# A change to a kernel

A Trainium2 kernel in raw Bass. Each change is traced through the code before it is run; then its result is given, and at the end why.

## The inputs

From the reference program:

~~~python
D_MODEL = 1024
BATCH = 1
SEQ = 512
DEPTH = 1
CONV_WIDTH = D_MODEL // 2
CONV_KERNEL = 31
N_HEADS = 8
HEAD_DIM = 64
ATT_WIDTH = N_HEADS * HEAD_DIM
N_BRANCH = 2
D_FF = -(-8 * D_MODEL // (3 * 256)) * 256
IN_COLS = 2 * CONV_WIDTH + 3 * ATT_WIDTH + N_BRANCH * D_MODEL
Q_BLOCK = 128
EPS = 1e-6
FOX_HEADS = 8
FOX_WIDTH = FOX_HEADS * HEAD_DIM
DIFF_HEADS = 4
DIFF_QK_DIM = 64
DIFF_V_DIM = 2 * DIFF_QK_DIM
DIFF_WIDTH = DIFF_HEADS * DIFF_V_DIM
MIX_WIDTH = FOX_WIDTH + DIFF_WIDTH
D_FF_2 = ((8 * D_MODEL + 767) // 768) * 256
BLOCK_Q = 128
NEG_INF = -1e30
SPLIT_SIZES = (
    FOX_WIDTH,
    FOX_WIDTH,
    FOX_WIDTH,
    FOX_HEADS,
    2 * DIFF_HEADS * DIFF_QK_DIM,
    2 * DIFF_HEADS * DIFF_QK_DIM,
    DIFF_WIDTH,
)
IN_WIDTH = sum(SPLIT_SIZES)
_drawn_inputs = setup_inputs
def setup_inputs(seed=0):
    out = dict(first_inputs(seed))
    for name, value in second_inputs(seed + 1).items():
        if name != "x":
            out[name + "_2"] = value
    return out
def setup_inputs(seed=0):
    import zlib
    import numpy as np
    out = dict(_drawn_inputs(seed))
    spreads = {}
    factors = {'pre_mix_g': 4.247,
     'post_mix_g': 4.002,
     'pre_ffn_g': 4.256,
     'post_ffn_g': 5.415,
     'conv_b': 4.513,
     'conv_ln_g': 7.31,
     'conv_ln_b': 7.859,
     'mix_norm_g_2': 4.346,
     'lambda_q1_2': 200.0,
     'lambda_k1_2': 4.554,
     'lambda_q2_2': 84.72,
     'lambda_k2_2': 23.272,
     'diff_norm_g_2': 24.225,
     'ffn_norm_g_2': 5.349,
     'final_norm_g_2': 23.182}
    for name, (base, spread) in spreads.items():
        noise = np.random.default_rng([zlib.crc32(name.encode()), seed]).standard_normal(out[name].shape)
        drawn = base * np.exp(spread * noise) if base else spread * noise
        out[name] = __import__('jax').numpy.asarray(drawn.astype(out[name].dtype))
    for name, factor in factors.items():
        out[name] = (out[name] * factor).astype(out[name].dtype)
    return out
~~~

## The kernel

This version passes the check below. Parts that the changes do not touch are left out, as marked.

~~~python
from contextlib import ExitStack
import concourse.bass as bass
from concourse import mybir
P = 128
D = 1024
SEQ = 512
KT = D // P
NB = SEQ // P
HEADS = 8
HD = 64
CT = 512 // P
TAPS = 31
# ... lines 13 to 17 left out
LAM_INIT = 0.2
SQRT_MAX = 1.8446742e19
MEAN_MAX = 2.65845e36
RING = 3
RAW = 3
AHEAD = 2
PANEL = 1024
# ... lines 25 to 52 left out
ITEMS, FIRST, AT, ORDER, ORDER_AT, UNIT = [], {}, [], [], [], {}
for _name, _n in STREAM:
    FIRST[_name] = len(AT)
    for _i in range(_n):
        ORDER_AT.append(len(ORDER))
        if _name in SEVENS:
            UNIT[len(AT)] = SEVENS.index(_name), _i
            ORDER.append(("unit", len(AT)))
            AT.append(None)
            continue
        AT.append(len(ITEMS))
        ORDER.append(("item", len(ITEMS)))
        ITEMS.append((_name, _i))
        for _ in range(ADA_AFTER.get((_name, _i), 0)):
# ... lines 67 to 72 stand in the diff
    ACT, ALU, AX = mybir.ActivationFunctionType, mybir.AluOpType, mybir.AxisListType
    ctx = ExitStack()
    with ctx:
        top = [(nc.sbuf_base + 63) // 64 * 64]
        def place(name, shape, dt, at=None):
            size = 2 if dt == bf16 else 4
            for s in shape[1:]:
                size *= s
            if at is None:
                at = top[0]
                top[0] += (size + 63) // 64 * 64
            assert at + size <= 229376, name
            return nc.alloc_sbuf_tensor_at(name, shape, dt, offset=at)
        K = 1024
# ... lines 87 to 92 left out
        y_ffn = place("y_ffn", [P, KT, SEQ], f32, at=h_at)
# ... lines 94 to 97 left out
        raw = [place(f"raw{i}", [P, PANEL], f32) for i in range(RAW)]
        w_hi = [place(f"w_hi{i}", [P, PANEL], f32r) for i in range(RING)]
        w_lo = [place(f"w_lo{i}", [P, PANEL], f32r) for i in range(RING)]
        cols = place("cols", [P, NCOLS], f32)
        mod = place("mod", [P, 48], f32)
        gain = place("gain", [P, 4, KT], f32)
# ... lines 104 to 111 left out
        qk_scale = place("qk_scale", [P, 2], f32)
        eps = place("eps", [P, 1], f32)
        mod_b = place("mod_b", [P, KT], f32)
        lam4 = place("lam4", [P, 4, HD], f32)
        lam_s = place("lam_s", [P, 8], f32)
        stat = place("stat", [P, 4, 3, NB], f32)
        t_at = top[0]
        t_buf = [place(f"t_buf{i}", [P, SEQ], f32) for i in range(2)]
        sq = [place(f"sq{i}", [P, SEQ], f32) for i in range(2)]
        acc = place("acc", [P, SEQ], f32)
        rstd = place("rstd", [P, SEQ], f32)
# ... lines 123 to 125 left out
        A0 = top[0]
# ... lines 127 to 152 left out
        s_lo = {n: place(f"{n}_lo", [P, HALF, TOK], f32r, at=A0 + (at + 4) * K) for n, at in S_AT.items()}
        s_f = {n: place(f"{n}_f", [P, HALF, TOK], f32, at=A0 + (at + 4) * K) for n, at in S_AT.items()}
# ... lines 155 to 160 stand in the diff
        v2_lo = place("v2_lo", [P, NB, SEQ], f32r, at=A0 + 56 * K)
        v3_hi = place("v3_hi", [P, NB, SEQ], f32r, at=A0 + 64 * K)
# ... lines 163 to 169 left out
        fc_f = place("fc_f", [P, SEQ], f32, at=A0 + 64 * K)
# ... lines 171 to 173 left out
        ps = ctx.enter_context(nc.psum_tensor("ps", [P, 8, SEQ], f32))
        def sem(name):
            return ctx.enter_context(nc.semaphore(name))
        raw_full = [sem(f"raw_full{i}") for i in range(RAW)]
        ada_in = [sem(f"ada_in{k}") for k in range(KT)]
        x_tile = [sem(f"x_tile{k}") for k in range(KT)]
        raw_used, hi_ready, panel_used, ada_dots_done = (sem("raw_used"), sem("hi_ready"), sem("panel_used"),
                                                         sem("ada_dots_done"))
        cols_in, c_in, x_again, lam_in, out_done = (sem("cols_in"), sem("c_in"), sem("x_again"),
                                                          sem("lam_in"), sem("out_done"))
# ... lines 184 to 186 left out
        sq_ready, sq_used, ms_ready, ms_log, rstd_ready = (sem("sq_ready"), sem("sq_used"), sem("ms_ready"),
                                                           sem("ms_log"), sem("rstd_ready"))
        t_ready, th_ready, h_ready, yt_ready, x_ready = (sem("t_ready"), sem("th_ready"), sem("h_ready"),
                                                         sem("yt_ready"), sem("x_ready"))
# ... lines 191 to 193 left out
        hi_of = {n: sem(f"hi_of_{n}") for n in ("qk1", "v1", "qk2", "v2", "v3", "qk3")}
        lo_of = {n: sem(f"lo_of_{n}") for n in ("qk1", "v1", "qk2", "v2", "v3", "qk3")}
# ... lines 196 to 200 left out
        out_done_of = {n: sem(f"out_done_{n}") for n in ("ffn_out1", "ffn_out2", "wout_a", "wout_b")}
# ... lines 202 to 223 left out
        flog_b, flog_ln, fc_ready = sem("flog_b"), sem("flog_ln"), sem("fc_ready")
        lam_dot, lam_exp = sem("lam_dot"), sem("lam_exp")
# ... lines 226 to 228 left out
        dn_clamp, inverse, scaled, out_ready = sem("dn_clamp"), sem("inverse"), sem("scaled"), sem("out_ready")
        def col(name, i=0, n=1):
            return cols[:, COLS[name] + i:COLS[name] + i + n]
        QK = [0, 4, 1, 5, 2, 6, 3, 7]
        QK2_AT = [0, 1, 3, 4, 5, 6, 7, 8]
        K3_AT = [8, 9, 10, 11, 4, 5, 6, 7]
        QK1_BANK = [0, 1, 2, 3, 4, 5, 6, 7]
        V1_BANK = [3, 4, 5, 6]
        GATE_BANK = [7] * 9 + [0, 1, 2, 7, 0, 1, 2]
# ... lines 238 to 244 stand in the diff
        MS_BANK = {1: 7, 2: 5, 3: 6, 4: 0, 5: 1, 6: 6, 7: 0}
        CV_MEAN, CV_VAR = 3, 4
# ... lines 247 to 250 left out
        Q_BANK = [(0, 0), (0, 128), (1, 0), (2, 0)]
# ... lines 252 to 257 left out
        def out_last(name, m):
            if m % 4 == 3:
                return panel_used, FIRST[name] + (FT * m + FT - 1) // 8 + 1
            return out_done_of[name], m - m // 4 + 1
        def half_last(name, m):
            return (panel_used, FIRST[name] + m // 2 + 1) if m % 2 else (out_done_of[name], m // 2 + 1)
# ... lines 264 to 267 left out
        def unit_part(p):
# ... lines 269 to 274 stand in the diff
        TAP_N = {cj: n for n, cj in enumerate(TAP_ORDER)}
# ... lines 276 to 316 left out
        def _(pool):
# ... lines 318 to 339 left out
            nc.gpsimd.tensor_scalar(mod_b[:], col("ada_b", KT, KT), 1.0, None, ALU.add).then_inc(mod_one, 1)
            pool.wait_ge(mod_one, 1)
            for k in range(KT):
                pool.wait_ge(ada_dots_done, 2 * k + 2)
                nc.gpsimd.tensor_scalar(gain[:, 0, k:k + 1], mod[:, KT + k:KT + k + 1], mod_b[:, k:k + 1],
                                        col("pre_mix_g", k), ALU.add, ALU.mult).then_inc(mod_ready, 1)
                nc.gpsimd.tensor_scalar(mod[:, k:k + 1], mod[:, k:k + 1], col("ada_b", k), None, ALU.add)\
                    .then_inc(mod_ready, 1)
            for n, (c, j) in enumerate(SUM_ORDER):
# ... lines 349 to 351 left out
                nc.gpsimd.tensor_tensor(conv[:, c, :], conv[:, c, :], tap_buf[n % 3][:], ALU.add).then_inc(pool_tap, 1)
            def by_seven(s):
# ... lines 354 to 356 left out
                nc.gpsimd.tensor_tensor(s_f["s1"][:], a21, a22, ALU.add).then_inc(s_made, 1)
                pool.wait_ge(s_made, 4 * s + 1)
                nc.gpsimd.tensor_tensor(s_f["s2"][:], s_f["s1"][:], a11, ALU.subtract).then_inc(s_made, 1)
                pool.wait_ge(s_made, 4 * s + 2)
# ... lines 361 to 367 stand in the diff
            nc.gpsimd.iota(pos_i[0:1, :], pattern=[[1, SEQ]], base=0, channel_multiplier=0).then_inc(consts2, 1)
# ... lines 369 to 374 left out
        def _(act):
            seq, prepared = [0], [0]
            def link(ins):
                seq[0] += 1
                ins.then_inc(act_seq, 1)
                act.wait_ge(act_seq, seq[0])
            def tables(n):
                nc.scalar.add_instruction(mybir.InstLoadActFuncSet(name=f"I-{nc.next_id()}", act_func_set_id=n))
            def prepare(name, i):
                while prepared[0] <= min(FIRST[name] + i + AHEAD, N_PANELS - 1):
                    p = prepared[0]
                    if p in UNIT:
                        src, w, made = unit_part(p)
                        act.wait_ge(t_made, made)
# ... lines 389 to 397 stand in the diff
            def square(n, buf, src):
                if n >= 2:
# ... lines 400 to 415 stand in the diff
                    else:
                        nc.scalar.activation(h_hi[:, k, :], t_buf[k % 2][:], ACT.Copy).then_inc(th_ready, 1)
                    if keep and shift_of:
                        nc.scalar.activation(h_f[:, k, :], t_buf[k % 2][:], ACT.Identity, bias=shift_of(k))\
# ... lines 420 to 425 stand in the diff
                    .then_inc(hi_of[name], 1)
            def v_tiles(name, hi, banks):
                for tt in range(NB):
                    act.wait_ge(*v_last(name, tt))
                    nc.scalar.activation(hi[:, tt, :], ps[:, banks[tt], :], ACT.Copy).then_inc(hi_of[name], 1)
            def head_out(h, hi, ready, out):
                rows = slice(HD * (h % 2), HD * (h % 2) + HD)
                act.wait_ge(ready, h + 1)
                nc.scalar.activation(hi[rows, h // 2, :], ps[rows, 6, :], ACT.Copy).then_inc(out, 1)
# ... lines 435 to 442 left out
            for k in range(KT):
                prepare("glu", k - AHEAD)
                act.wait_ge(mod_ready, 2 * k + 2)
                act.wait_ge(t_ready, k + 1)
                nc.scalar.activation(h_hi[:, k, :], t_buf[k % 2][:], ACT.Identity, bias=mod[:, k:k + 1])\
                    .then_inc(th_ready, 1)
# ... lines 449 to 456 left out
            def first_taps():
                act.wait_ge(u_ready, CT)
                for c in range(2, CT):
                    nc.scalar.activation(conv[:, c, :], u_pad[:, c, 0:SEQ], ACT.Identity,
                                         scale=col("conv_w", c * TAPS), bias=col("conv_b", c)).then_inc(tap_prod, 1)
            def products(n):
                for c, j in SUM_ORDER[tapped[0]:tapped[0] + n]:
                    if tapped[0] >= 3:
                        act.wait_ge(pool_tap, tapped[0] - 2)
                    nc.scalar.activation(tap_buf[tapped[0] % 3][:], u_pad[:, c, j:j + SEQ], ACT.Copy,
                                         scale=col("conv_w", c * TAPS + j)).then_inc(tap_prod, 1)
# ... lines 468 to 573 left out
            def ffn_in(s):
# ... lines 575 to 608 left out
                for j in range(BY_SEVEN):
# ... lines 610 to 640 left out
                    nc.scalar.activation(t_buf[j % 2][:, 0:TOK], t_buf[j % 2][:, 0:TOK], ACT.Silu).then_inc(part_silu, 1)
# ... lines 642 to 648 left out
                prepare(out, 2 - AHEAD)
                for m in range(11, FT):
                    split(m)
            def out1_last(m):
                for i in range(FT * m // 8, FT * (m + 1) // 8):
                    prepare("ffn_out1", i)
# ... lines 655 to 681 stand in the diff
                    w = P * (qb + 1)
                    act.wait_ge(s_max, NB * n + max(qb + 1, 2))
# ... lines 684 to 689 left out
                    nc.scalar.activation(prob_of(n)[:, Q_AT[qb]:Q_AT[qb] + w], ps[:, bank, at:at + w], ACT.Exp,
                                         bias=stat[:, n % 4, 0, qb:qb + 1],
                                         accum_out=stat[:, n % 4, 1, qb:qb + 1]).then_inc(s_exp, 1)
            def transposed(n):
# ... lines 694 to 696 left out
                for c, lo, up in BY_KEY:
                    nc.scalar.activation(pt_hi[:, lo:up], ps[:, 3 + c, 0:up - lo], ACT.Copy).then_inc(pt_hi_s, 1)
# ... lines 699 to 704 left out
            v_tiles("v2", v2_hi, V2_BANK)
# ... lines 706 to 774 left out
        def _(dve):
            seq, taken, fed = [0], [0], [0]
            def link(ins):
                seq[0] += 1
                ins.then_inc(dve_seq, 1)
                dve.wait_ge(dve_seq, seq[0])
            def feed(name, i):
                upto = ORDER_AT[min(FIRST[name] + i + AHEAD, N_PANELS - 1)]
                while taken[0] <= upto:
                    kind, q = ORDER[taken[0]]
                    what, j = ITEMS[q] if kind == "item" else (kind, 0)
# ... lines 786 to 792 stand in the diff
                        nc.vector.scalar_tensor_tensor(out=raw[q % RAW][:], in0=raw[q % RAW][:], scalar=1.0,
                                                       in1=c_all[:], op0=ALU.mult, op1=ALU.mult,
                                                       accum_out=mod[:, j:j + 1]).then_inc(raw_used, 1)
# ... lines 796 to 802 stand in the diff
                n = 4 * BY_SEVEN * s + 4 * j
                dve.wait_ge(quad_in[j % 2], 32 * (s * ((BY_SEVEN + 1 - j % 2) // 2) + j // 2 + 1))
                nc.vector.tensor_tensor(quad(j, 1), quad(j, 5), quad(j, 2), ALU.subtract).then_inc(t_made, 1)
                dve.wait_ge(t_made, n + 1)
                nc.vector.tensor_tensor(quad(j, 4), quad(j, 6), quad(j, 1), ALU.subtract).then_inc(t_made, 1)
            def second_sums(s, j):
                n = 4 * BY_SEVEN * s + 4 * j
# ... lines 810 to 818 stand in the diff
                                                       op1=ALU.subtract).then_inc(h_ready, 1)
                    else:
                        nc.vector.tensor_tensor(h_lo[:, k, :], t_buf[k % 2][:], h_hi[:, k, :].bitcast(f32),
                                                ALU.subtract).then_inc(h_ready, 1)
# ... lines 823 to 836 stand in the diff
                    nc.vector.tensor_tensor(x[:, k, :], x[:, k, :], t_buf[k % 2][:], ALU.add).then_inc(x_ready, 1)
                dve.wait_ge(rstd_ready, n_root)
                for k in range(KT):
                    if k >= 2:
                        dve.wait_ge(x_ready, KT * n + k - 1)
                    nc.vector.scalar_tensor_tensor(out=t_buf[k % 2][:], in0=y[:, k, :], scalar=gain_of(k),
                                                   in1=rstd[:], op0=ALU.mult, op1=ALU.mult).then_inc(yt_ready, 1)
# ... lines 844 to 854 stand in the diff
                    if j == 0:
                        ins = nc.vector.tensor_scalar(conv[:, c, :], src, col("conv_w", c * TAPS), col("conv_b", c),
                                                      ALU.mult, ALU.add)
                    else:
                        dve.wait_ge(tap, TAP_N[c, j - 1] + 1)
                        ins = nc.vector.scalar_tensor_tensor(out=conv[:, c, :], in0=src,
                                                             scalar=col("conv_w", c * TAPS + j), in1=conv[:, c, :],
                                                             op0=ALU.mult, op1=ALU.add)
                    ins.then_inc(tap, 1)
                fed[0] = min(fed[0] + n, len(TAP_ORDER))
            def qk_lo_tile(name, i, bank, to, j, hi, lo, n):
                dve.wait_ge(hi_of[name], n)
                nc.vector.scalar_tensor_tensor(out=lo[:, to, :], in0=ps[:, bank, :], scalar=qk_scale[:, j:j + 1],
                                               in1=hi[:, to, :].bitcast(f32), op0=ALU.mult, op1=ALU.subtract)\
                    .then_inc(lo_of[name], 1)
            def v_tiles(name, hi, lo, banks):
                for tt in range(NB):
                    dve.wait_ge(hi_of[name], tt + 1)
                    nc.vector.tensor_tensor(lo[:, tt, :], ps[:, banks[tt], :], hi[:, tt, :].bitcast(f32),
                                            ALU.subtract).then_inc(lo_of[name], 1)
# ... lines 875 to 1005 left out
            def ffn_in(s):
# ... lines 1007 to 1086 left out
                feed(out, 2 - AHEAD)
                for n in range(11, FT):
                    split_lo(n)
            ffn_in(0)
            for m in range(KT):
                for i in range(22 * m // 8, 22 * (m + 1) // 8):
                    feed("ffn_out1", i)
                add_square(3 * KT + m)
            dve.wait_ge(raw_used, AT[FIRST["ffn_out1"] + 11])
# ... lines 1096 to 1112 stand in the diff
                nc.vector.tensor_copy(pos_f[:], pos_i[:]).then_inc(sel_ready, 1)
                dve.wait_ge(sel_ready, 2)
# ... lines 1115 to 1117 left out
                for h in range(DH):
                    nc.vector.tensor_scalar(slope[:, h, :], ones_d[:], D * 2.0 ** (-8.0 * (h + 1) / DH), None,
# ... lines 1120 to 1129 stand in the diff
                link(nc.vector.tensor_tensor(sq[0][0:32, :], acc[0:32, :], fc_hl[0:32, :].bitcast(f32), ALU.subtract))
# ... lines 1131 to 1144 stand in the diff
                    dve.wait_ge(p_ready, weights_of(n - 4))
                for qb in range(NB):
                    bank, at = Q_BANK[qb]
                    dve.wait_ge(s_done, NB * n + max(qb + 1, 2))
                    nc.vector.tensor_reduce(stat[:, n % 4, 0, qb:qb + 1], ps[:, bank, at:at + P * (qb + 1)],
                                            AX.X, ALU.max, negate=True).then_inc(s_max, 1)
            def fox_norm(n):
                dve.wait_ge(s_exp, NB * (n + 1))
                link(nc.vector.reciprocal(stat[:, n % 4, 2, :], stat[:, n % 4, 1, :]))
# ... lines 1154 to 1158 left out
            def low(n):
                for c, lo, up in BY_KEY:
                    dve.wait_ge(pt_hi_s, 3 * n + c + 1)
                    ins = nc.vector.tensor_tensor(pt_lo[:, lo:up], ps[:, 3 + c, 0:up - lo],
# ... lines 1163 to 1167 left out
            def combine(h):
# ... lines 1169 to 1180 left out
                for qb in range(NB):
                    a, b = Q_AT[qb], Q_AT[qb] + P * (qb + 1)
                    dve.wait_ge(scaled, NB * h + qb + 1)
                    ins = nc.vector.scalar_tensor_tensor(out=first[:, a:b], in0=first[:, a:b],
# ... lines 1185 to 1193 left out
            v_tiles("v2", v2_hi, v2_lo, V2_BANK)
# ... lines 1195 to 1290 left out
            for m in range(KT):
# ... lines 1292 to 1296 left out
                add_square(6 * KT + m)
            dve.wait_ge(rstd_ready, 7)
            for k in range(KT):
                nc.vector.scalar_tensor_tensor(out=x[:, k, :], in0=x[:, k, :], scalar=col("final_norm_g_2", k),
                                               in1=rstd[:], op0=ALU.mult, op1=ALU.mult).then_inc(out_ready, 1)
        @block.tensor
        def _(pe):
            def mul(out, w, v, start, stop, **kw):
                nc.tensor.matmul(out, w[0], v[0], start=start, stop=False, **kw)
# ... lines 1306 to 1312 stand in the diff
            def tile(name, i, bank, moving):
                halves_ready(name, i)
                for k in range(KT):
                    ins = mul(ps[:, bank, :], panel(name, i, P * k), moving(k), k == 0, k == KT - 1)
                ins.then_inc(panel_used, 1)
            def two_tiles(name, ia, ib, banks, moving, ready):
                halves_ready(name, ia)
                halves_ready(name, ib)
                for k in range(KT):
                    pe.wait_ge(*ready(k))
                    for i, bank in zip((ia, ib), banks):
                        ins = mul(ps[:, bank, :], panel(name, i, P * k), moving(k), k == 0, k == KT - 1)
                        if k == KT - 1:
                            ins.then_inc(panel_used, 1)
            def h(k):
                return h_hi[:, k, :], h_lo[:, k, :]
            def sum_over_features(n):
                pe.wait_ge(sq_used, KT * n)
                nc.tensor.matmul(ps[:, MS_BANK[n], :], ones_d[:], acc[:], start=True, stop=True).then_inc(ms_ready, 1)
            def sum_squares(n):
                for k in range(KT):
# ... lines 1334 to 1339 stand in the diff
                busy(bank, 4)
                pe.wait_ge(rstd_ready, n)
                busy(bank, 6)
            def v_product(name, banks, free):
                for b in range(4):
                    halves_ready(name, b)
                    for tt in range(NB):
                        if b == 0:
                            pe.wait_ge(*free(tt))
                        for kk in range(2):
                            k = 2 * b + kk
                            at = slice(P * tt, P * (tt + 1))
                            ins = mul(ps[:, banks[tt], :], (h_hi[:, k, at], h_lo[:, k, at]),
                                      panel(name, b, SEQ * kk, SEQ), k == 0, k == KT - 1)
                        if tt == NB - 1:
                            ins.then_inc(panel_used, 1)
                        elif b == 3:
                            ins.then_inc(v_done[name], 1)
            def busy(bank, n):
                for _ in range(n):
                    nc.tensor.matmul(ps[:, bank, 0:P], ones_d[:], ones_d[:], start=True, stop=True)
# ... lines 1361 to 1365 left out
            pe.wait_ge(rstd_ready, 1)
# ... lines 1367 to 1400 left out
            def suffix_sums(n):
                pe.wait_ge(sp_ready, n + 1)
                for kb in range(NB):
                    c, at = KEY_BANK[kb]
                    bank = 3 * (n % 2) + c
# ... lines 1406 to 1468 left out
            for m in range(KT):
# ... lines 1470 to 1484 left out
                ins.then_inc(panel_used, 1)
# ... lines 1486 to 1494 left out
            busy(1, 4)
            pe.wait_ge(rstd_ready, 2)
            busy(1, 4)
            pe.wait_ge(yt_ready, 1)
            busy(1, 4)
            sum_squares(3)
            after_sums(3, 1)
# ... lines 1502 to 1508 stand in the diff
                first, second = slice(0, TOK), slice(TOK, SEQ)
# ... lines 1510 to 1528 left out
                def last_product(j):
                    u = unit(j, 3)
                    pe.wait_ge(part_out, 4 * (pairs0 + j) + U3_OUT)
                    part(ps[:, banks_of(j)[0], first], u, 0, a22, False).then_inc(panel_used, 1)
                pe.wait_ge(prod_of[name], 2)
                for j in range(BY_SEVEN):
# ... lines 1535 to 1552 left out
                    part(ps[:, bank_c, first], u, 0, a12).then_inc(panel_used, 1)
# ... lines 1554 to 1559 left out
                    part(ps[:, bank_a, first], u, 0, s3, False).then_inc(panel_used, 1)
                last_product(BY_SEVEN - 1)
            def ffn_out(name, ins_name):
                for m in range(KT):
                    for k in range(FT):
                        i, part = (FT * m + k) // 8, (FT * m + k) % 8
                        if part == 0 or k == 0:
                            halves_ready(name, i)
# ... lines 1568 to 1571 left out
                        ins = mul(ps[:, OUT_BANK[m], :], panel(name, i, P * part),
                                  (act_hi[:, k, :], act_lo[:, k, :]), k == 0, k == FT - 1)
                        if part == 7:
# ... lines 1575 to 1581 stand in the diff
            busy(2, 4)
            pe.wait_ge(rstd_ready, 4)
# ... lines 1584 to 1597 stand in the diff
                for qb in range(NB):
                    bank, at = Q_BANK[qb]
                    if n and qb != 1:
                        pe.wait_ge(s_exp, NB * (n - 1) + max(qb + 1, 2))
                    nc.tensor.matmul(ps[:, bank, at + P * qb:at + P * (qb + 1)], ident_b[:], mask_qk[:],
                                     start=at == 0, stop=False, **free)
                for qb in range(NB):
                    bank, at = Q_BANK[qb]
# ... lines 1606 to 1612 left out
            def transpose_map(n, buf):
# ... lines 1614 to 1616 left out
                else:
                    pe.wait_ge(lo_of["v3"], NB)
# ... lines 1619 to 1627 left out
            def diff_scores(n):
                i = (n - HEADS) // 2
                pe.wait_ge(lo_of["qk3"], 5 + i)
# ... lines 1631 to 1635 left out
                cols_ = slice(P * (i // 2), P * (i // 2) + P)
                weighted_v(lambda kb: (v2_hi[:, kb, cols_], v2_lo[:, kb, cols_]), (pt_hi, pt_lo), po_done)
# ... lines 1638 to 1648 stand in the diff
            for i in range(HEADS):
                transpose_map(i, prob_of(i))
# ... lines 1651 to 1660 left out
            def mean_square(i):
                pe.wait_ge(dn_sq, i + 1)
                nc.tensor.matmul(ps[:, 6, :], ones_v[:], sq[i % 2][:], start=True, stop=True).then_inc(dn_ms, 1)
# ... lines 1664 to 1671 left out
            def fox_part(m):
                if m % 2 == 0:
                    halves_ready("wout_a", m // 2)
                pe.wait_ge(x_add["wout_a"], m) if m else pe.wait_ge(lo_of["qk3"], 8)
# ... lines 1676 to 1700 left out
            def wout_part(m, k):
                ins = mul(ps[:, WOUT_BANK[m], :], panel("wout_b", m // 2, P * (CT * (m % 2) + k)),
                          (m_hi[:, 8 + k, :], m_lo[:, 8 + k, :]), k == 0, k == CT - 1)
                if k == CT - 1:
                    ins.then_inc(panel_used if m % 2 else out_done_of["wout_b"], 1)
# ... lines 1706 to 1712 left out
            for m in range(4, KT):
                halves_ready("wout_b", m // 2)
                if m == 7:
                    pe.wait_ge(x_add["wout_b"], 1)
                for k in range(CT):
# ... lines 1718 to 1724 stand in the diff
    import numpy as np
    import concourse.bacc as bacc
# ... lines 1727 to 1729 left out
    def by_tile(w):
        w = w.reshape(w.shape[0] // P, P, -1, P).transpose(2, 0, 1, 3).reshape(-1, 8, P, P)
        return w.transpose(0, 2, 1, 3).reshape(-1, P, PANEL)
# ... lines 1733 to 1764 left out
        "ffn_out1": by_tile(ffo),
        "qk2": np.insert(by_tile(w2[:, 0:1024])[qk_order], 2, by_tile(flog), axis=0),
# ... lines 1767 to 1775 left out
    feed, t = {}, {}
# ... lines 1777 to 1785 left out
~~~

## The check

Each version is built for the chip and then run in the instruction-level simulator with its race detector on. The run must end, and the outputs must be finite and agree with the reference within bounds. A version can fail by a data race, a semaphore race, a deadlock, NaN or inf, wrong values, a read of memory that it has not written, or a refusal by the build. The simulator fills memory that was never written with NaN and refuses most reads of bytes that still belong to an earlier tile.

## Change 1, to the kernel above

~~~diff
--- before.py
+++ after.py
@@ -67,6 +67,18 @@
             ORDER.append(("item", len(ITEMS)))
             ITEMS.append(("ada", FIRST_ADA + sum(n == "ada" for n, _ in ITEMS)))
 N_PANELS = len(AT)
+ASIDE = {FIRST["qk2"] + 2: (0, FIRST["ffn_out1"] + 21), FIRST["qk2"] + 3: (1, FIRST["ffn_out1"] + 21)}
+SLOT, SLOT_FREE, _last = [], [], []
+for _p in range(N_PANELS):
+    if _p in ASIDE:
+        SLOT.append(RING + ASIDE[_p][0])
+        SLOT_FREE.append(ASIDE[_p][1])
+        continue
+    SLOT.append(len(_last) % RING)
+    SLOT_FREE.append(_last[-RING] + 1 if len(_last) >= RING else 0)
+    _last.append(_p)
+UNSCALED = 5
+U_TILES = [i for i in range(UNSCALED) if i != 2]
 assert ITEMS[-1] == ("ffn_out2", 21) and sum(n == "ada" for n, _ in ITEMS) == 48 - FIRST_ADA
 def build(nc, t):
     f32, f32r, bf16, i32 = mybir.dt.float32, mybir.dt.float32r, mybir.dt.bfloat16, mybir.dt.int32
@@ -155,6 +167,12 @@
         s_f["s3"] = place("s3_f", [P, HALF, TOK], f32, at=A0 + 24 * K)
         s_hi["s3"], s_lo["s3"] = h_hi[:, 0:HALF, TOK:SEQ], h_lo[:, 0:HALF, TOK:SEQ]
         S_ORDER = ("s1", "s2", "s4", "s3")
+        w_hi += [place(f"w_hi{RING + i}", [P, PANEL], f32r, at=A0 + 48 * K + 8 * K * i) for i in range(2)]
+        w_lo += [place(f"w_lo{RING + i}", [P, PANEL], f32r, at=A0 + 52 * K + 8 * K * i) for i in range(2)]
+        u_hi = place("u_hi", [P, KT, SEQ], f32r, at=A0 + 74 * K)
+        u_lo = [place(f"u_lo{k}", [P, SEQ], f32r, at=A0 + (16 if k < KT // 2 else 32) * K + 2 * K * k)
+                for k in range(KT)]
+        u_out = [place(f"u_out{i}", [P, SEQ], f32, at=A0 + 16 * K + 2 * K * i) for i in range(2)]
         m_hi = place("m_hi", [P, 12, SEQ], f32r, at=A0)
         m_lo = place("m_lo", [P, 12, SEQ], f32r, at=A0 + 24 * K)
         v2_hi = place("v2_hi", [P, NB, SEQ], f32r, at=A0 + 48 * K)
@@ -238,7 +256,7 @@
         MERGE_BANK = [(5, 6), (1, 2)]
         WO_BANK = [3, 4, 7, 0]
         OUT_BANK = [4, 5, 6, 7, 0, 1, 2, 3]
-        QK2_BANK = [3, 4, 5, 6, 7, 3, 4, 5, 6]
+        QK2_BANK = [3, 4, 5, 6, 7, 0, 1, 2, 3]
         V2_BANK = [7, 3, 4, 5]
         V3_BANK = [6, 7, 3, 4]
         WOUT_BANK = [0, 1, 2, 3, 4, 5, 7, 0]
@@ -269,6 +287,9 @@
             s, n = UNIT[p]
             j, part = UNITS[n]
             return quad(j, UNIT_AT[part], UNIT_W[part]), SEQ * UNIT_W[part], 4 * BY_SEVEN * s + 4 * j + part + 1
+        T_AT = [0, KT, 2 * KT, 3 * KT + len(U_TILES)]
+        H_AT = [0, KT, 3 * KT, 4 * KT]
+        U_AT = 2 * KT
         def banks_of(j):
             return 6 + j % 2, j % 2, 2
         TAP_ORDER = [(c, j) for j in range(TAPS) for c in range(2)]
@@ -361,7 +382,7 @@
                 nc.gpsimd.tensor_tensor(s_f["s4"][:], a12, s_f["s2"][:], ALU.subtract).then_inc(s_made, 1)
                 nc.gpsimd.tensor_tensor(s_f["s3"][:], a11, a21, ALU.subtract).then_inc(s_made, 1)
             by_seven(0)
-            pool.wait_ge(h_ready, 3 * KT)
+            pool.wait_ge(x_ready, 2 * KT)
             nc.gpsimd.memset(sel_f[:], 0.0).then_inc(consts2, 1)
             nc.gpsimd.memset(pos_i[:], 0).then_inc(consts2, 1)
             pool.wait_ge(consts2, 2)
@@ -389,9 +410,9 @@
                     else:
                         src, w = raw[AT[p] % RAW][:], PANEL
                         act.wait_ge(raw_full[AT[p] % RAW], 16 * (AT[p] // RAW + 1))
-                    if p >= RING:
-                        act.wait_ge(panel_used, p - RING + 1)
-                    nc.scalar.activation(w_hi[p % RING][:, 0:w], src, ACT.Copy).then_inc(hi_ready, 1)
+                    if SLOT_FREE[p]:
+                        act.wait_ge(panel_used, SLOT_FREE[p])
+                    nc.scalar.activation(w_hi[SLOT[p]][:, 0:w], src, ACT.Copy).then_inc(hi_ready, 1)
                     prepared[0] += 1
             def used(name, i):
                 act.wait_ge(panel_used, FIRST[name] + i + 1)
@@ -400,16 +421,16 @@
                     act.wait_ge(sq_used, n - 1)
                 nc.scalar.activation(buf, src, ACT.Square).then_inc(sq_ready, 1)
             def root(n):
-                if n in (1, 3, 5):
+                if n in (1, 3):
                     act.wait_ge(sq_used, KT * n)
                 else:
-                    act.wait_ge(ms_ready, (2, 4, 6, 7).index(n) + 1)
+                    act.wait_ge(ms_ready, (2, 4, 5, 6, 7).index(n) + 1)
                 nc.scalar.activation(rstd[:], ps[:, MS_BANK[n], :], ACT.Ln, bias=eps[:]).then_inc(ms_log, 1)
                 act.wait_ge(ms_log, n)
                 nc.scalar.activation(rstd[:], rstd[:], ACT.Exp, scale=-0.5).then_inc(rstd_ready, 1)
-            def h_halves(n, shift_of=None, keep=False):
+            def h_halves(n, shift_of=None, keep=False, between=None):
                 for k in range(KT):
-                    act.wait_ge(t_ready, KT * n + k + 1)
+                    act.wait_ge(t_ready, T_AT[n] + k + 1)
                     if shift_of:
                         nc.scalar.activation(h_hi[:, k, :], t_buf[k % 2][:], ACT.Identity, bias=shift_of(k))\
                             .then_inc(th_ready, 1)
@@ -420,6 +441,8 @@
                             .then_inc(hf_ready, 1)
                     elif keep:
                         nc.scalar.activation(h_f[:, k, :], t_buf[k % 2][:], ACT.Copy).then_inc(hf_ready, 1)
+                    if between:
+                        between(k)
             def qk_tile(name, i, bank, to, j, hi):
                 used(name, i)
                 nc.scalar.activation(hi[:, to, :], ps[:, bank, :], ACT.Copy, scale=qk_scale[:, j:j + 1])\
@@ -655,27 +678,34 @@
                 act.wait_ge(*out_last("ffn_out1", m))
             ffn_in(0)
             y_tiles("ffn_out1", 3, lambda m: OUT_BANK[m], y_ffn, out1_last)
+            prepare("qk2", UNSCALED - 1 - AHEAD)
             tables(LN_EXP_TABLES)
             root(4)
             for k in range(KT):
                 act.wait_ge(x_ready, KT + k + 1)
+                nc.scalar.activation(u_hi[:, k, :], x[:, k, :], ACT.Copy, scale=col("mix_norm_g_2", k))\
+                    .then_inc(th_ready, 1)
                 square(4 * KT + k, sq[k % 2][:], x[:, k, :])
             root(5)
-            h_halves(2)
-            act.wait_ge(lam_dot, 2)
-            nc.scalar.activation(lam_s[:, 2:4], lam_s[:, 0:2], ACT.Exp).then_inc(lam_exp, 1)
+            h_halves(2, between=lambda k: prepare("qk2", UNSCALED + k - AHEAD) if k < 2 else None)
+            def u_tile(n):
+                act.wait_ge(t_ready, 3 * KT + n + 1)
+                nc.scalar.activation(m_hi[:, QK[n], :], u_out[n % 2][:], ACT.Copy).then_inc(hi_of["qk2"], 1)
             def flog_parts():
-                act.wait_ge(flog_b, 1)
+                act.wait_ge(flog_b, 2)
                 link(nc.scalar.activation(t_buf[0][:], fc_f[:], ACT.Abs))
                 link(nc.scalar.activation(t_buf[0][:], t_buf[0][:], ACT.Exp, scale=-1.0))
                 nc.scalar.activation(t_buf[0][:], t_buf[0][:], ACT.Ln, bias=1.0).then_inc(flog_ln, 1)
-            for i in range(9):
+            prepare("qk2", UNSCALED)
+            flog_parts()
+            for n in range(len(U_TILES)):
+                u_tile(n)
+            act.wait_ge(lam_dot, 2)
+            nc.scalar.activation(lam_s[:, 2:4], lam_s[:, 0:2], ACT.Exp).then_inc(lam_exp, 1)
+            for i in range(UNSCALED, 9):
                 prepare("qk2", i)
-                if i == 2:
-                    flog_parts()
-                else:
-                    j = QK2_AT.index(i)
-                    qk_tile("qk2", i, QK2_BANK[i], QK[j], j % 2, m_hi)
+                j = QK2_AT.index(i)
+                qk_tile("qk2", i, QK2_BANK[i], QK[j], j % 2, m_hi)
             def exps(n):
                 for qb in range(NB):
                     bank, at = Q_BANK[qb]
@@ -786,7 +816,7 @@
                     if what == "unit":
                         src, w, _ = unit_part(q)
                         dve.wait_ge(hi_ready, q + 1)
-                        nc.vector.tensor_tensor(w_lo[q % RING][:, 0:w], src, w_hi[q % RING][:, 0:w].bitcast(f32),
+                        nc.vector.tensor_tensor(w_lo[SLOT[q]][:, 0:w], src, w_hi[SLOT[q]][:, 0:w].bitcast(f32),
                                                 ALU.subtract).then_inc(unit_lo, 1)
                     elif what == "ada":
                         dve.wait_ge(raw_full[q % RAW], 16 * (q // RAW + 1))
@@ -796,7 +826,7 @@
                     else:
                         p = FIRST[what] + j
                         dve.wait_ge(hi_ready, p + 1)
-                        nc.vector.tensor_tensor(w_lo[p % RING][:], raw[q % RAW][:], w_hi[p % RING][:].bitcast(f32),
+                        nc.vector.tensor_tensor(w_lo[SLOT[p]][:], raw[q % RAW][:], w_hi[SLOT[p]][:].bitcast(f32),
                                                 ALU.subtract).then_inc(raw_used, 1)
                     taken[0] += 1
             def first_sums(s, j):
@@ -810,9 +840,9 @@
                 nc.vector.tensor_tensor(quad(j, 5), quad(j, 6), quad(j, 5), ALU.subtract).then_inc(t_made, 1)
                 dve.wait_ge(t_made, n + 2)
                 nc.vector.tensor_tensor(quad(j, 0), quad(j, 3), quad(j, 4), ALU.subtract).then_inc(t_made, 1)
-            def normalise(n, n_root, gain_of, shift_of=None, kept=None):
+            def normalise(n, n_root, gain_of, shift_of=None, kept=None, between=None):
                 def lo(k):
-                    dve.wait_ge(th_ready, KT * n + k + 1)
+                    dve.wait_ge(th_ready, H_AT[n] + k + 1)
                     if shift_of:
                         nc.vector.scalar_tensor_tensor(out=h_lo[:, k, :], in0=t_buf[k % 2][:], scalar=shift_of(k),
                                                        in1=h_hi[:, k, :].bitcast(f32), op0=ALU.add,
@@ -823,14 +853,40 @@
                 dve.wait_ge(rstd_ready, n_root)
                 for k in range(KT):
                     if k >= 2:
-                        dve.wait_ge(h_ready, KT * n + k - 1)
+                        dve.wait_ge(h_ready, H_AT[n] + k - 1)
                     if k >= 2 and kept is not None:
                         dve.wait_ge(hf_ready, KT * kept + k - 1)
                     nc.vector.scalar_tensor_tensor(out=t_buf[k % 2][:], in0=x[:, k, :], scalar=gain_of(k),
                                                    in1=rstd[:], op0=ALU.mult, op1=ALU.mult).then_inc(t_ready, 1)
                     if k:
                         lo(k - 1)
+                        if between:
+                            between(k - 1)
                 lo(KT - 1)
+            def add_unscaled():
+                def add(k):
+                    dve.wait_ge(yt_ready, KT + k + 1)
+                    nc.vector.tensor_tensor(x[:, k, :], x[:, k, :], t_buf[k % 2][:], ALU.add).then_inc(x_ready, 1)
+                def scaled(k):
+                    if k >= 2:
+                        dve.wait_ge(x_ready, KT + k - 1)
+                    nc.vector.scalar_tensor_tensor(out=t_buf[k % 2][:], in0=y_ffn[:, k, :], scalar=gain[:, 3, k:k + 1],
+                                                   in1=rstd[:], op0=ALU.mult, op1=ALU.mult).then_inc(yt_ready, 1)
+                def lo(k):
+                    dve.wait_ge(th_ready, U_AT + k + 1)
+                    nc.vector.scalar_tensor_tensor(out=u_lo[k][:], in0=x[:, k, :], scalar=col("mix_norm_g_2", k),
+                                                   in1=u_hi[:, k, :].bitcast(f32), op0=ALU.mult, op1=ALU.subtract)\
+                        .then_inc(h_ready, 1)
+                dve.wait_ge(rstd_ready, 4)
+                scaled(0)
+                for k in range(KT):
+                    add(k)
+                    if k + 1 < KT:
+                        scaled(k + 1)
+                    lo(k)
+                    if k:
+                        add_square(4 * KT + k - 1, opens=k == 1)
+                add_square(5 * KT - 1)
             def add_normed(n, y, n_root, gain_of):
                 def add(k):
                     dve.wait_ge(yt_ready, KT * n + k + 1)
@@ -844,11 +900,14 @@
                     if k:
                         add(k - 1)
                 add(KT - 1)
-            def add_square(n):
+            def add_square(n, opens=False):
                 dve.wait_ge(sq_ready, n + 1)
                 if n % KT:
                     dve.wait_ge(sq_used, n)
-                nc.vector.tensor_tensor(acc[:], acc[:], sq[n % 2][:], ALU.add).then_inc(sq_used, 1)
+                if opens:
+                    nc.vector.tensor_copy(acc[:], sq[n % 2][:]).then_inc(sq_used, 1)
+                else:
+                    nc.vector.tensor_tensor(acc[:], acc[:], sq[n % 2][:], ALU.add).then_inc(sq_used, 1)
             def taps(n):
                 for c, j in TAP_ORDER[fed[0]:fed[0] + n]:
                     src = u_pad[:, c, j:j + SEQ]
@@ -1096,17 +1155,10 @@
             link(nc.vector.tensor_tensor(mod[:, 40:48], mod[:, 40:48], col("ada_b", 40, KT), ALU.add))
             link(nc.vector.tensor_tensor(gain[:, 3, :], mod[:, 40:48], col("post_ffn_g", 0, KT), ALU.mult))
             dve.wait_ge(y_out["ffn_out1"], KT)
-            add_normed(1, y_ffn, 4, lambda k: gain[:, 3, k:k + 1])
-            normalise(2, 5, lambda k: col("mix_norm_g_2", k))
-            dve.wait_ge(lam_in, 16)
-            for i in range(2):
-                nc.vector.scalar_tensor_tensor(out=lam4[:, 2 * i, :], in0=lam4[:, 2 * i, :], scalar=1.0,
-                                               in1=lam4[:, 2 * i + 1, :], op0=ALU.mult, op1=ALU.mult,
-                                               accum_out=lam_s[:, i:i + 1]).then_inc(lam_dot, 1)
-            dve.wait_ge(lam_exp, 1)
-            link(nc.vector.tensor_tensor(lam_s[:, 4:5], lam_s[:, 3:4], lam_s[:, 2:3], ALU.subtract))
-            link(nc.vector.tensor_scalar(lam_s[:, 5:6], lam_s[:, 4:5], -LAM_INIT, None, ALU.add))
-            link(nc.vector.tensor_scalar(lam_s[:, 6:7], col("diff_norm_g_2"), 1.0 - LAM_INIT, None, ALU.mult))
+            feed("qk2", UNSCALED - 1 - AHEAD)
+            add_unscaled()
+            normalise(2, 5, lambda k: col("mix_norm_g_2", k),
+                      between=lambda k: feed("qk2", UNSCALED + k - AHEAD) if k < 2 else None)
             def row_terms():
                 dve.wait_ge(consts2, 7)
                 nc.vector.tensor_copy(sel[:], sel_f[:]).then_inc(sel_ready, 1)
@@ -1120,10 +1172,13 @@
                                             ALU.mult).then_inc(sel_ready, 1)
             def flog_sums():
                 dve.wait_ge(panel_used, FIRST["qk2"] + 3)
-                nc.vector.tensor_scalar(fc_f[:], ps[:, QK2_BANK[2], :], col("b_forget_2"), None, ALU.add)\
-                    .then_inc(flog_b, 1)
+                nc.vector.tensor_tensor(sq[1][:], ps[:, QK2_BANK[2], :], rstd[:], ALU.mult).then_inc(flog_b, 1)
                 dve.wait_ge(flog_b, 1)
+                nc.vector.tensor_scalar(fc_f[:], sq[1][:], col("b_forget_2"), None, ALU.add).then_inc(flog_b, 1)
+                dve.wait_ge(flog_b, 2)
                 link(nc.vector.tensor_scalar(t_buf[1][:], fc_f[:], 0.0, None, ALU.min))
+                u_tile(0)
+                u_tile(1)
                 dve.wait_ge(flog_ln, 1)
                 link(nc.vector.tensor_tensor_scan(acc[:], t_buf[1][:], t_buf[0][:], 0.0, ALU.add, ALU.subtract))
                 link(nc.vector.tensor_copy(fc_hl[0:32, :], acc[0:32, :]))
@@ -1131,14 +1186,39 @@
                 nc.vector.tensor_copy(fc_hl[32:64, :], sq[0][0:32, :]).then_inc(fc_ready, 1)
                 nc.vector.tensor_copy(fc_hl[64:96, :], acc[0:32, :]).then_inc(fc_ready, 1)
                 nc.vector.tensor_copy(fc_hl[96:128, :], sq[0][0:32, :]).then_inc(fc_ready, 1)
-            for i in range(9):
+            def u_tile(n):
+                i = U_TILES[n]
+                dve.wait_ge(panel_used, FIRST["qk2"] + UNSCALED)
+                if n >= 2:
+                    dve.wait_ge(lo_of["qk2"], n - 1)
+                nc.vector.scalar_tensor_tensor(out=u_out[n % 2][:], in0=ps[:, QK2_BANK[i], :],
+                                               scalar=qk_scale[:, n % 2:n % 2 + 1], in1=rstd[:], op0=ALU.mult,
+                                               op1=ALU.mult).then_inc(t_ready, 1)
+            def u_tile_lo(n):
+                dve.wait_ge(hi_of["qk2"], n + 1)
+                nc.vector.tensor_tensor(m_lo[:, QK[n], :], u_out[n % 2][:], m_hi[:, QK[n], :].bitcast(f32),
+                                        ALU.subtract).then_inc(lo_of["qk2"], 1)
+            feed("qk2", UNSCALED)
+            flog_sums()
+            for n in range(2, len(U_TILES)):
+                u_tile_lo(n - 2)
+                u_tile(n)
+            for n in range(len(U_TILES) - 2, len(U_TILES)):
+                u_tile_lo(n)
+            dve.wait_ge(lam_in, 16)
+            for i in range(2):
+                nc.vector.scalar_tensor_tensor(out=lam4[:, 2 * i, :], in0=lam4[:, 2 * i, :], scalar=1.0,
+                                               in1=lam4[:, 2 * i + 1, :], op0=ALU.mult, op1=ALU.mult,
+                                               accum_out=lam_s[:, i:i + 1]).then_inc(lam_dot, 1)
+            dve.wait_ge(lam_exp, 1)
+            link(nc.vector.tensor_tensor(lam_s[:, 4:5], lam_s[:, 3:4], lam_s[:, 2:3], ALU.subtract))
+            link(nc.vector.tensor_scalar(lam_s[:, 5:6], lam_s[:, 4:5], -LAM_INIT, None, ALU.add))
+            link(nc.vector.tensor_scalar(lam_s[:, 6:7], col("diff_norm_g_2"), 1.0 - LAM_INIT, None, ALU.mult))
+            for i in range(UNSCALED, 9):
                 feed("qk2", i)
-                if i == 2:
-                    flog_sums()
-                else:
-                    j = QK2_AT.index(i)
-                    qk_lo_tile("qk2", i, QK2_BANK[i], QK[j], j % 2, m_hi, m_lo, j + 1)
-                if i == 6:
+                j = QK2_AT.index(i)
+                qk_lo_tile("qk2", i, QK2_BANK[i], QK[j], j % 2, m_hi, m_lo, j + 1)
+                if i == UNSCALED:
                     row_terms()
             def maxima(n):
                 if n >= 4:
@@ -1306,7 +1386,7 @@
                 nc.tensor.matmul(out, w[0], v[1], start=False, stop=False, **kw)
                 return nc.tensor.matmul(out, w[1], v[0], start=False, stop=stop, **kw)
             def panel(name, i, c0, n=P):
-                s = (FIRST[name] + i) % RING
+                s = SLOT[FIRST[name] + i]
                 return w_hi[s][:, c0:c0 + n], w_lo[s][:, c0:c0 + n]
             def halves_ready(name, i):
                 pe.wait_ge(raw_used, AT[FIRST[name] + i] + 1)
@@ -1334,6 +1414,21 @@
                     pe.wait_ge(sq_ready, KT * (n - 1) + k + 1)
                     nc.tensor.matmul(ps[:, MS_BANK[n], :], ones_d[:], sq[k % 2][:], start=k == 0, stop=k == KT - 1)\
                         .then_inc(sq_used, 1)
+            def many_tiles(name, many, banks, hi, lo, ready):
+                for i in many:
+                    halves_ready(name, i)
+                for k in range(KT):
+                    pe.wait_ge(th_ready, ready + k + 1)
+                    for i, bank in zip(many, banks):
+                        w = panel(name, i, P * k)
+                        nc.tensor.matmul(ps[:, bank, :], w[0], hi(k), start=k == 0, stop=False)
+                        nc.tensor.matmul(ps[:, bank, :], w[1], hi(k), start=False, stop=False)
+                    pe.wait_ge(h_ready, ready + k + 1)
+                    for i, bank in zip(many, banks):
+                        w = panel(name, i, P * k)
+                        ins = nc.tensor.matmul(ps[:, bank, :], w[0], lo(k), start=False, stop=k == KT - 1)
+                        if k == KT - 1:
+                            ins.then_inc(panel_used, 1)
             def after_sums(n, bank):
                 busy(bank, 2)
                 pe.wait_ge(ms_log, n)
@@ -1502,7 +1597,7 @@
             def ffn_in(s, n):
                 name, seven = ("ffn_in1", "ffn_in2")[s], SEVENS[s]
                 pairs0, sums0 = BY_SEVEN * s, 4 * s
-                two_tiles(name, 0, 1, (0, 1), h, lambda k: (h_ready, n * KT + k + 1))
+                two_tiles(name, 0, 1, (0, 1), h, lambda k: (h_ready, n + k + 1))
                 for i in range(1, PLAIN):
                     tile(name, 2 * i, 2 * i, h)
                     tile(name, 2 * i + 1, 2 * i + 1, h)
@@ -1575,7 +1670,7 @@
                             ins.then_inc(panel_used, 1)
                         elif k == FT - 1:
                             ins.then_inc(out_done_of[name], 1)
-            ffn_in(0, 1)
+            ffn_in(0, H_AT[1])
             ffn_out("ffn_out1", "ffn_in1")
             sum_over_features(4)
             pe.wait_ge(ms_log, 4)
@@ -1584,14 +1679,18 @@
             busy(2, 4)
             pe.wait_ge(yt_ready, KT + 1)
             busy(2, 4)
-            sum_squares(5)
-            after_sums(5, 2)
-            two_tiles("qk2", 0, 1, QK2_BANK[0:2], h, lambda k: (h_ready, 2 * KT + k + 1))
-            for i in range(2, 9):
-                if i >= 5:
-                    pe.wait_ge(lo_of["qk2"], i - 4 if i < 7 else i - 5)
-                if i == 7:
-                    pe.wait_ge(flog_b, 1)
+            pe.wait_ge(x_ready, KT + 1)
+            busy(2, 4)
+            def u(k):
+                return u_hi[:, k, :], u_lo[k][:]
+            many_tiles("qk2", range(UNSCALED - 1), QK2_BANK, lambda k: u_hi[:, k, :], lambda k: u_lo[k][:], U_AT)
+            sum_over_features(5)
+            tile("qk2", UNSCALED - 1, QK2_BANK[UNSCALED - 1], u)
+            two_tiles("qk2", UNSCALED, UNSCALED + 1, QK2_BANK[UNSCALED:UNSCALED + 2], h,
+                      lambda k: (h_ready, H_AT[2] + k + 1))
+            for i in range(UNSCALED + 2, 9):
+                if i == 8:
+                    pe.wait_ge(lo_of["qk2"], 1)
                 tile("qk2", i, QK2_BANK[i], h)
             def softmax_scores(n, q_tile, k_tile, row_term):
                 rows = rows_of(n)
@@ -1638,11 +1737,11 @@
             def qk3(i):
                 pe.wait_ge(lo_of["qk3"], i) if i else pe.wait_ge(lo_of["v3"], 2)
                 tile("qk3", i, 7, h)
-            pe.wait_ge(lo_of["qk2"], 2)
+            pe.wait_ge(lo_of["qk2"], 7)
             pe.wait_ge(fc_ready, 3)
             pe.wait_ge(sel_ready, 4 + DH)
             fox_scores(0)
-            v_product("v2", V2_BANK, lambda tt: (lo_of["qk2"], (4, 5, 6, 7)[tt]))
+            v_product("v2", V2_BANK, lambda tt: (lo_of["qk2"], (4, 8, 8, 8)[tt]))
             fox_scores(1)
             v_product("v3", V3_BANK, lambda tt: (lo_of["qk2"], 8) if tt == 0 else (lo_of["v2"], tt))
             qk3(0)
@@ -1718,7 +1817,7 @@
                     wout_part(m, k)
             sum_over_features(6)
             after_sums(6, 2)
-            ffn_in(1, 3)
+            ffn_in(1, H_AT[3])
             ffn_out("ffn_out2", "ffn_in2")
             sum_over_features(7)
 def kernel(**inputs):
~~~

### Trace

1. Hunks in order.
- Tables: `ASIDE`, `SLOT`, `SLOT_FREE`, `UNSCALED = 5`, `U_TILES = [0,1,3,4]`.
- Buffers over A0: two extra `w_hi`/`w_lo` slots (48K to 64K), `u_hi` (74K to 90K), `u_lo[0..3]` (16K to 24K), `u_lo[4..7]` (40K to 48K), `u_out` (16K to 20K).
- `QK2_BANK` becomes 3,4,5,6,7,0,1,2,3; `T_AT`, `H_AT`, `U_AT` are count bases.
- Pool: a wait moves from `h_ready` to `x_ready, 2 * KT`.
- Act: slot indexing, `root` with `ms_ready` for 5, `u_hi` writes, `between`, new `u_tile`, reordered flog and lambda.
- DVE: slot indexing, `add_unscaled`, `opens`, `flog_sums` with `rstd`, `u_tile`/`u_tile_lo`, lambda moved, `row_terms` at i=5.
- PE: `many_tiles`, `sum_over_features(5)`, new waits before tile 8, `fox_scores(0)` and `v2`.

2. Slots. `_last` runs ffn_out1 19, 20, 21, qk2 0, 1, 4, 5, 6, 7, 8. So qk2 0 is freed by ffn 19, 1 by 20, 4 by 21, 5 by qk2 0 (count FIRST+1), 6 by qk2 1 (FIRST+2), 7 by qk2 4 (FIRST+5), 8 by qk2 5 (FIRST+6). PE increments `panel_used` as 0,1,2,3, then 4, then 5,6, then 7, 8, so counts name the right panels. The four panels of `many_tiles` sit in four distinct slots, panel 4 in a fifth.

3. May the aside slots be written while `ffn_out1` still reads its activations? The guard is 21 panels used. Panel 21 holds products 168 to 175, which are m=7, k=14..21, so only tiles k≥14 are still read. The placement of `act_hi`/`act_lo` is left out. In any case `y_tiles` for m=7 waits `panel_used` FIRST+22 before `prepare("qk2", 2)` runs on the same stream, and earlier `prepare("ffn_out1", 21)` reaches only qk2+1. The aside slots are therefore written after the whole product.

4. Deadlock around the feeds? Act's `prepare("qk2", 2)` converts panels 2 to 4. Raw for +4 needs `raw_used` of +1, which DVE gives in its m=7 trip, before it waits for `y_out`. DVE then feeds 2..4 before `add_unscaled`. In `normalise(2)`, `between(0)` wants `hi_ready` of +5; Act runs h_hi[0], then prepares +5, needing FIRST+1. PE reaches that once U tiles k=0..7 are complete, and all of these precede `normalise(2)`. Trip 1 is alike with +6. Then `prepare("qk2", 5)` gives +7 after tile 4, which needs only u data. No cycle.

5. `add_unscaled`: `scaled(0)` gives yt 9; `add(0)` waits yt 9 and gives x_ready 9; `scaled(1)`, `lo(0)` waits th 17. At k=1: `add(1)` waits yt 10, `scaled(2)` waits x_ready 9, which frees t_buf[0]; `lo(1)`; `add_square(32, opens=True)` copies sq[0] to `acc`. At k=7: `add`, `lo(7)` waits th 24, `add_square(38)`, finally 39. Act at k squares 32+k, waiting `sq_used` 31+k for buffer reuse, which is the add two back; at k=7 it waits 38, supplied by `add_square(37)` in DVE's k=6 trip. Consistent.

6. Is `acc` overwritten while PE still reads it for sum 4? DVE waited `rstd_ready, 4`, which follows `ms_ready`. Closed. The total of `sq_used` is 40 after this phase, the same as when PE counted, so `KT * n` in `sum_over_features` still holds. `ms_ready` now has five increments, and the tuple (2,4,5,6,7) gives waits 1..5. A left-out literal wait on it is not visible.

7. Count bases. `th_ready`/`h_ready`: h0 to 8, h1 to 16, u to 24 (`U_AT` 16), h2 to 32 (`H_AT[2]` 24), h3 from 32. `t_ready`: 8, 16, 24, then four u tiles to 28, and `T_AT[3]` is 28. `ffn_in` receives 8 and 32. They agree.

8. `many_tiles`. For each bank it does w_hi·hi, w_lo·hi, then w_hi·lo, start only on k=0, stop on the last. The groups are in separate banks 3,4,5,6, so one start clears no other group's written bits, by the Trainium skill's PSUM page. The old readers of banks 3 to 6 finished: PE waits `x_ready` 9, behind `y_out` KT. Bank 7 likewise.

9. Sum 5 lands in bank 1 and tile 6 also uses bank 1. Tile 6's first product waits `h_ready` 25, which follows `rstd_ready` 5, hence the read by `root(5)`. Bank 0 of tile 5 had `root(4)`, done. Bank 2 had only `busy` since `ffn_out1`'s m=6, whose readers are behind `y_out` KT. Tile 8 rewrites bank 3 after `lo_of` 1, which follows `u_tile(0)`, the only reader of that bank. These close.

10. Overlap of `u_out[0..1]` with `u_lo[0..1]`: DVE writes after `panel_used` FIRST+5. Tile 4 is the last reader of u, and MATMULs complete in program order. m_hi tiles 0..7 cover 0 to 16K and m_lo tiles 0..7 cover 24K to 40K; neither touches u_out or u_lo. QK for n=0..3 is 0,4,1,5 and scale index n%2 equals j%2 for tiles 0,1,3,4.

11. u pipeline: `u_tile(0)`, `u_tile(1)` inside `flog_sums` give t_ready 25, 26. Act first runs `flog_parts` on `flog_b` 2, giving `flog_ln`, then its u tiles. DVE does `u_tile_lo(0)` on hi_of 1, and `u_tile(2)` waits lo_of 1, so u_out[0] is free on both engines. The last trip, `u_tile(3)`, waits lo_of 2. Act's `lam_dot` wait comes after all four u tiles, and DVE computes the dots after its fourth low half. No cycle.

12. Arithmetic. Scaling columns of the product by `rstd` (per token, equal on all partitions) after the matmul equals normalising x before it, since the gain is already in u. The forget tile gets `rstd` before its bias. `rstd` is the fifth root by then. Each DVE op has at most one PSUM tensor input; all PSUM access is on Act, DVE and PE.

13. sq[1] in `flog_sums`: its previous reader, `add_square(39)`, precedes `rstd_ready` 5. t_buf[0] written by Act: `lo(6)` is earlier on DVE's in-order queue than `flog_b` 2. fc_f's write is awaited by `flog_b` 2 before both readers.

14. Later waits. `fox_scores(0)` writes banks 0,1,2, last held by tiles 5,6,7, j=4,5,6; `lo_of` 7 covers them. v2 banks 7,3,4,5: bank 7 needs lo 4, bank 3 needs lo 8, banks 4 and 5 are covered by 8. v3 begins with bank 6 under 8. The aside slots under v2 halves are read before panel_used FIRST+4, long before.

15. Pool now starts its constants at `x_ready` 16, while u, the aside slots and `u_lo` are live. The addresses of `sel_f`, `pos_i` and their kin are left out; if one lay in 16K to 24K, 40K to 64K or 74K to 90K there would be a race. The printed `fc_f` at 64K and the start of `u_hi` at 74K suggest the gap is reserved for them. The upper bound A0+90K also cannot be formed.

16. Weighing: no printed line yields a fault. The riskiest new access is `u_out` over `u_lo`, closed by `dve.wait_ge(panel_used, FIRST["qk2"] + UNSCALED)`. The remaining risk is a race with Pool's constants or another left-out overlay. The forecast is a pass.

Verdict before the run: it passes the check (chance of passing: 77 in 100).

### Result

The version passed the check.

## Why change 1 passed

A near version deadlocked:

~~~text
DeadlockException: Deadlock detected!
simulate(): machine quiescent with 24 timeline(s) still parked — deadlock:
  core 0 I-10881: parked on SemWait { wait: SyncWait { sync_type: semaphore, id: 119, ant_name: Some("raw_used"), wait_mode: sem_ge_imm, wait_value: Some(115), wait_reg: None }, receive_overhead_ns: 12 }
  core 0 I-2373: parked on SemWait { wait: SyncWait { sync_type: semaphore, id: 137, ant_name: Some("ms_ready"), wait_mode: sem_ge_imm, wait_value: Some(3), wait_reg: None }, receive_overhead_ns: 8 }
[cut]
~~~

From that version to this one:

~~~diff
--- before.py
+++ after.py
@@ -1156,4 +1156,5 @@
             link(nc.vector.tensor_tensor(gain[:, 3, :], mod[:, 40:48], col("post_ffn_g", 0, KT), ALU.mult))
             dve.wait_ge(y_out["ffn_out1"], KT)
+            feed("qk2", UNSCALED - 1 - AHEAD)
             add_unscaled()
             normalise(2, 5, lambda k: col("mix_norm_g_2", k),
~~~

The easiest break is who makes the low halves of `qk2` panels 2 to 4, and when.

The vector stream's last `feed("ffn_out1", 21)` reaches only panel `qk2`+1. The next feed inside `normalise(2, 5, ...)` comes after `dve.wait_ge(rstd_ready, n_root)` with 5. That root waits `ms_ready` at `(2, 4, 5, 6, 7).index(5) + 1`, which is 3. The increment comes from `sum_over_features(5)`, which the tensor stream issues only after `many_tiles`. `many_tiles` first calls `halves_ready` for panels 0 to 3, a wait on `raw_used`.

So panels 2 and 3 must be fed before the vector stream's wait on `rstd_ready` 5. Panel 4 is not part of this cycle: `tile("qk2", UNSCALED - 1, ...)` stands after `sum_over_features(5)`, so `normalise` could still supply it. The line `feed("qk2", UNSCALED - 1 - AHEAD)`, placed before `add_unscaled()`, feeds all three: 2 + 2 = 4.

The near version lacks exactly that line. Its message shows I-2373 parked on `ms_ready` at 3, which fits `root(5)`, and I-10881 parked on `raw_used` at 115, likely the tensor engine's wait for panel `qk2`+2. The vector engine is then likely parked on `rstd_ready` 5, closing the cycle. That wait is in the part cut.

The rule comes from the code: a feed may not stand behind a wait that needs the fed panel.

On a chip. No chip run of this version is shown, and a pass in the simulator leaves that open.

The trace in hindsight. The forecast was right. Step 4 decided it: "DVE then feeds 2..4 before `add_unscaled`" is the very line the near version lacks, though the step did not spell out the cycle through `ms_ready` 3 that its absence makes.



Step 15 rested on left-out addresses of `sel_f` and `pos_i` and guessed at a reserved gap. The pass settles, in the simulator, that Pool's constants do not race with the live u buffers, and that the upper bound fits. Step 6's doubt about an unseen literal wait on `ms_ready` is settled the same way. Step 3 left the placement of `act_hi` open but closed the aside slots by `panel_used` FIRST+22, which holds.

To carry over. When a product is moved ahead of a normalisation that used to come first, check that each engine's stream prepares every weight panel the product needs before that stream's first wait on a result issued after the product.
